# A change to a kernel

A Trainium2 kernel in raw Bass. Each change is traced through the code before it is run; then its result is given, and at the end why.

## The inputs

From the reference program:

~~~python
D_MODEL = 2048
BATCH = 1
SEQ = 256
DEPTH = 1
GMLP_CHUNK = 128
GMLP_GROUPS = 4
GMLP_GROUP_DIM = 128
GMLP_WIDTH = GMLP_GROUPS * GMLP_GROUP_DIM
DN_HEADS = 8
DN_HEAD_DIM = 128
DN_WIDTH = DN_HEADS * DN_HEAD_DIM
DN_CONV = 4
DN_CHUNK = 64
XA_HEADS = 4
XA_HEAD_DIM = 128
XA_WIDTH = XA_HEADS * XA_HEAD_DIM
N_MEM = 256
MIX_WIDTH = GMLP_WIDTH + DN_WIDTH + XA_WIDTH
EPS = 1e-6
SEG_WIDTHS = (GMLP_WIDTH, GMLP_WIDTH, GMLP_WIDTH,
              DN_WIDTH, DN_WIDTH, DN_WIDTH, DN_WIDTH, DN_HEADS, DN_HEADS,
              XA_WIDTH, XA_WIDTH)
IN_WIDTH = sum(SEG_WIDTHS)
SPLIT_POINTS = tuple(sum(SEG_WIDTHS[:i + 1]) for i in range(len(SEG_WIDTHS) - 1))
CHUNK = 64
Q_BLOCK = 2 * CHUNK
HEAD_DIM = 128
SB_HEADS = 8
FOX_HEADS = 8
SB_WIDTH = SB_HEADS * HEAD_DIM
FOX_WIDTH = FOX_HEADS * HEAD_DIM
IN_SPLITS = [SB_WIDTH, SB_WIDTH, SB_WIDTH,
             FOX_WIDTH, FOX_WIDTH, FOX_WIDTH,
             FOX_HEADS,
             D_MODEL, D_MODEL]
PEER_HEADS = 8
def setup_inputs(seed=0):
    out = dict(first_inputs(seed))
    for name, value in second_inputs(seed + 1).items():
        if name != "x":
            out[name + "_2"] = value
    return out
def setup_inputs(seed=0):
    import zlib
    import numpy as np
    out = dict(_drawn_inputs(seed))
    spreads = {}
    factors = {'mem_norm_g': 4.917,
     'norm_mix_gain_2': 2.681,
     'norm_final_gain_2': 7.358,
     'norm_ffn_gain_2': 4.768}
    for name, (base, spread) in spreads.items():
        noise = np.random.default_rng([zlib.crc32(name.encode()), seed]).standard_normal(out[name].shape)
        drawn = base * np.exp(spread * noise) if base else spread * noise
        out[name] = __import__('jax').numpy.asarray(drawn.astype(out[name].dtype))
    for name, factor in factors.items():
        out[name] = (out[name] * factor).astype(out[name].dtype)
    return out
~~~

## The kernel

This version passes the check below. Parts that the changes do not touch are left out, as marked.

~~~python
import concourse.bass as bass
from concourse import mybir
from concourse.alu_op_type import AluOpType as ALU
from contextlib import ExitStack
F32 = mybir.dt.float32
F32R = mybir.dt.float32r
U32 = mybir.dt.uint32
ACT = mybir.ActivationFunctionType
AX = mybir.AxisListType.X
P = 128
D = 2048
KT = D // P
S = 256
TT = S // P
EPS = 1e-6
SCALE = float(P) ** -0.5
NEG_INF = -1e30
DN_HEADS = 8
HEADS = 8
XA_HEADS = 4
GROUPS = 4
CHUNK = 64
CHUNKS = S // CHUNK
LEVELS = 6
TAPS = 4
TOPK = 16
RING = 4
HALF = KT // 2
ONEHOTS = 16
GATE_GROUPS = (1, 1, 2) * 4
KV_UNITS, IN_UNITS, OUT_UNITS, IN2_UNITS, BR_UNITS = 8, 52, KT, 80, KT // 2 * 2
EXPERT_CHUNKS = 8
CHUNK_UNITS = 2 * KT
U_KV = 0
U_IN = U_KV + KV_UNITS
U_OUT = U_IN + IN_UNITS
U_IN2 = U_OUT + OUT_UNITS
U_BR = U_IN2 + IN2_UNITS
U_OUT2 = U_BR + BR_UNITS
U_Q = U_OUT2 + OUT_UNITS
U_EXP = U_Q + OUT_UNITS
U_END = U_EXP + EXPERT_CHUNKS * CHUNK_UNITS
AHEAD = 3
IDENT, ONES, TRI_LE, TRI_LT, TRI_GT, C64_LE, C64_GT, IOTA, LEVEL0 = range(9)
NCONST = LEVEL0 + LEVELS
G_MEM, G_LN, G_FINAL, G_MIX, G_FFN, G_OUT = range(6)
def shape_constants():
    import numpy as np
    a, b = np.arange(P)[:, None], np.arange(P)[None, :]
    same = (a // CHUNK) == (b // CHUNK)
    rows = [a == b, a >= 0 * b, a <= b, a < b, a > b, same & (a <= b), same & (a > b), 0 * a + b]
    for lev in range(LEVELS):
        s = 1 << lev
        rows.append((a // (2 * s) == b // (2 * s)) & (a // s < b // s))
    return np.ascontiguousarray(np.stack([(r + 0 * b).astype(np.float32) for r in rows], 1))
def expert_order():
    order = [("up", e) for e in range(AHEAD)] + [("down", 0)]
    for e in range(AHEAD, EXPERT_CHUNKS):
        order += [("up", e), ("down", e - AHEAD + 1)]
    return order + [("down", e) for e in range(EXPERT_CHUNKS - AHEAD + 1, EXPERT_CHUNKS)]
ORDER = expert_order()
def first_unit(kind, e):
    return U_EXP + KT * ORDER.index((kind, e))
class Chain:
    def __init__(self, eng, sem):
        self.eng, self.sem, self.n, self.steps = eng, sem, 0, 0
    def __call__(self, ins):
        ins.then_inc(self.sem, 1)
        self.n = self.n + 1
        self.steps += 1
        self.eng.wait_ge(self.sem, self.n)
    def loop(self, start, end, per, body):
        base, s0 = self.n, self.steps
        with self.eng.Fori(start, end) as i:
            self.n = i * per + (base - start * per)
            body(i)
        assert self.steps - s0 == per, (self.steps - s0, per)
        self.n = base + (end - start) * per
def program(nc, ap, out, g_dram):
    ctx = ExitStack()
    with ctx:
        base = [16512]
        def at(name, shape, off, dt=F32):
            return nc.alloc_sbuf_tensor_at(name, shape, dt, offset=off)
        def take(nbytes):
            off = base[0]
            base[0] += (nbytes + 31) // 32 * 32
            assert base[0] <= 229344, base[0]
            return off
        def sem(name):
            return ctx.enter_context(nc.semaphore(name))
        K = 1024
# ... lines 93 to 95 left out
        X = at("X", [P, KT, S], take(16 * K))
        o_T = take(16 * K)
# ... lines 98 to 105 left out
        wab_lo = at("wab_lo", [P, KT, 24], take(KT * 24 * 4), F32R)
        small = at("small", [P, 48], take(192))
        rstd = at("rstd", [P, S], take(S * 4))
        o_A = base[0]
        A = lambda k: o_A + int(k * K)
        def c(n):
            return cst[:, n, :]
        ab_bias, a_log, f_bias, eps = small[:, 16:32], small[:, 32:40], small[:, 40:48], small[:, 9:10]
        ident = c(IDENT)
        ones = c(ONES)
        mixed = at("mixed", [P, KT, S], A(0))
        qkv = at("qkv", [P, 24, S], A(16))
        cq = at("cq", [P, XA_HEADS, S], A(40))
        gv = at("gv", [P, GROUPS, S], A(44))
# ... lines 120 to 125 left out
        wab = at("wab", [P, KT, 24], A(44))
        mvf = at("mvf", [P, XA_HEADS, S], A(32))
        xa_p = at("xa_p", [P, 8, S], o_T)
        xa_pt = at("xa_pt", [P, XA_HEADS, TT, S], o_T + 8 * K)
        vt = at("vt", [P, GROUPS, TT, P], o_T)
        vsq = at("vsq", [P, GROUPS, S], o_T + 4 * K)
        wst = at("wst", [P, GROUPS, P], A(60))
        bs_row = at("bs_row", [1, GROUPS * P], A(62))
        mean = at("mean", [P, S], o_T + 12 * K)
        kbg = at("kbg", [P, 16, P], o_hi)
        kd = at("kd", [P, 16, P], o_hi + 8 * K)
        at_ = at("at_", [P, 16, P], o_lo)
        ait = at("ait", [P, 16, P], o_lo + 8 * K)
        pt = at("pt", [P, 16, P], o_T)
        qt = at("qt", [P, 16, P], o_T + 8 * K)
        dec = at("dec", [P, 16, P], A(40))
        xt = at("xt", [P, 16, P], A(48))
        expr = at("expr", [P, 8, S], A(48))
        st = at("st", [P, 8, P], A(48))
        vn = at("vn", [P, 8, P], A(52))
        odn = at("odn", [P, 8, S], o_lo)
        vb = at("vb", [P, 16, P], A(32))
        kcd = at("kcd", [P, 16, P], A(24))
        sm = A(64.5)
        nx = at("nx", [P, 16], sm)
        rs = at("rs", [P, 16], sm + 64)
        gbt = at("gbt", [P, TT, 2, 8], sm + 128)
        gcol = at("gcol", [P, TT, 2, 8], sm + 256)
        ecol = at("ecol", [P, TT, 2, 8], sm + 384)
        bex = at("bex", [P, TT, 8], sm + 512)
        gc8 = at("gc8", [8, S], sm + 640)
        bt8 = at("bt8", [8, S], sm + 640 + K)
        ab16 = at("ab16", [16, S], sm + 640)
        egl = at("egl", [P, 8, CHUNKS], sm + 640 + 2 * K)
        splus = at("splus", [P, TT, 8], sm + 768 + 2 * K)
        decay = at("decay", [P, 8], sm + 832 + 2 * K)
        qk_sq = [at("k_sq", [P, 8, S], o_lo), at("q_sq", [P, 8, S], o_hi)]
        qk_rs = [at("k_rs", [P, 8, S], o_lo + 8 * K), at("q_rs", [P, 8, S], o_hi + 8 * K)]
        qa = at("qa", [P, 8, S], o_T)
        ka = at("ka", [P, 8, S], o_T + 8 * K)
        va = at("va", [P, 8, S], A(0))
        qb = at("qb", [P, 8, S], A(8))
# ... lines 168 to 205 left out
        banks = ctx.enter_context(nc.psum_tensor("banks", [P, 8, 512], F32))
        unit_ps = banks[:, 0:2, :]
        ps = banks[:, 2:8, :]
        psf = ps.rearrange("p b n -> p (b n)")
        ps_a = banks[:, 4:8, :].rearrange("p b n -> p (b n)")
# ... lines 211 to 220 left out
        def sg(name):
            if name not in signals:
                signals[name] = sem(name)
            return signals[name]
        def gated(e):
            up = hid_upper if e < EXPERT_CHUNKS - 2 else (xhi, xlo)[e % 2]
            return up, hid_lower[e % 3]
        def pq(g):
            two = banks[:, 6:8, :] if g % 2 == 0 else banks[:, 0:2, :]
            return two[:, 0, :], two[:, 1, :]
        block = ctx.enter_context(nc.Block())
        @block.sync
        def _(sp):
# ... lines 234 to 237 left out
            sp.dma_start(wab[:], ap["w_abf"]).then_inc(cst_in, 16)
            sp.dma_start(small[:, 0:1], ap["dn_g"]).then_inc(cst_in, 16)
            sp.dma_start(small[:, 1:9], ap["gmlp_ln"]).then_inc(cst_in, 16)
            sp.dma_start(small[:, 16:48], ap["head_rows"]).then_inc(cst_in, 16)
            sp.dma_start(X[:], ap["x"]).then_inc(x_ld, 16)
            def load(src, u0, i, j):
                lead = i * 8 + (2 * (u0 + j) - 6)
                if not (isinstance(lead, int) and lead <= 0):
                    sp.wait_ge(lo_ready, lead)
                n = i * RING + j
                sp.dma_start(raw[:, j, :, :].rearrange("p k m -> p (k m)"),
                             src[bass.ds(n, 1)].rearrange("a p n -> p (a n)")).then_inc(raw_in[j], 16)
            def stream(src, n, u0, first=0):
                with sp.Fori(first, n // RING) as i:
                    for j in range(RING):
                        load(src, u0, i, j)
# ... lines 254 to 271 left out
        def _(pool):
            def lower(n):
                with pool.Fori(0, n) as i:
                    for j in range(RING):
                        for h in range(2):
                            s = (2 * j + h) % 4
                            pool.wait_ge(hi_ready, i * 8 + (2 * j + h + 1))
                            pool.tensor_tensor(wlo[:, s, :, :], raw[:, j, h * HALF:(h + 1) * HALF, :],
                                               whi[:, s, :, :].bitcast(F32), ALU.subtract).then_inc(lo_ready, 1)
            lower(U_END // RING)
        @block.scalar
        def _(act):
            step = Chain(act, a_chain)
            def conv_unit(i, u0, d):
                j = d % RING
                act.wait_ge(raw_in[j], i * 16 + 16 * ((u0 + d) // RING + 1))
                for h in range(2):
                    lead = i * 8 + (2 * (u0 + d) + h - 3)
                    if not (isinstance(i, int) and lead <= 0):
                        act.wait_ge(pe_half, lead)
                    act.activation(whi[:, (2 * j + h) % 4, :, :], raw[:, j, h * HALF:(h + 1) * HALF, :],
                                   ACT.Copy).then_inc(hi_ready, 1)
            def segment(u0, n, body=None, first=False, after=None):
                def run(i):
                    for j in range(RING):
                        if u0 + j + 1 < U_END or not isinstance(i, int):
                            conv_unit(i, u0, j + 1)
                        if body:
                            body(i, j, u0)
                        if after and j in after:
                            after[j]()
                if after:
                    assert n == RING
                    return run(0)
                if first:
                    run(0)
                with act.Fori(1 if first else 0, n // RING) as i:
                    run(i)
            def into(dst, func):
                def body(i, j, u0):
                    act.wait_ge(pe_half, i * 8 + (2 * (u0 + j) + 2))
                    act.activation(dst[:, bass.ds(i * RING + j, 1), :], unit_ps[:, j % 2:j % 2 + 1, 0:S], func
                                   ).then_inc(evac[j % 2], 1)
                return body
            def wait_units(u):
                act.wait_ge(evac[0], u // 2)
                act.wait_ge(evac[1], u // 2)
            def norm_squares(n, src):
                for q in range(4):
                    act.activation(T16[:, 4 * q:4 * q + 4, :], src[:, 4 * q:4 * q + 4, :], ACT.Square).then_inc(norm_sq, 1)
            def residual_segment(n, u0):
                segment(u0, 8)
                for q in range(4):
                    act.wait_ge(evac[0], (u0 + 4 * q + 4) // 2)
                    act.wait_ge(evac[1], (u0 + 4 * q + 4) // 2)
                    act.activation(T16[:, 4 * q:4 * q + 4, :], X[:, 4 * q:4 * q + 4, :], ACT.Square).then_inc(norm_sq, 1)
                    if q < 1 or (q < 2 and u0 + KT < U_END):
                        segment(u0 + 8 + 4 * q, 4)
                    elif q == 1:
                        segment(u0 + 12, 4, after={3: lambda: None})
            def rsqrt_of(dst, sums, n):
                step(act.activation(dst, sums, ACT.Ln, scale=1.0 / n, bias=eps))
                return act.activation(dst, dst, ACT.Exp, scale=-0.5)
            def norm_root(n):
                act.wait_ge(norm_sum, n + 1)
                if n == 0:
                    act.wait_ge(sg("eps_set"), 1)
                rsqrt_of(rstd[:], psf[:, 0:S], D).then_inc(norm_std, 1)
            def upper(ready, src=T16):
                for q in range(4):
                    act.wait_ge(*ready[q])
                    act.activation(xhi[:, 4 * q:4 * q + 4, :], src[:, 4 * q:4 * q + 4, :], ACT.Copy).then_inc(lin_hi, 1)
# ... lines 344 to 372 left out
            def conv_quad(i):
                for j in range(RING):
                    conv_unit(i, U_IN + 28, j + 1)
                    if not (isinstance(i, int) and j == 0):
                        act.wait_ge(conv_y, i * 4 + j)
                        act.activation(qkv[:, bass.ds(i * RING + (j - 1), 1), :], ycv[:, (j + 1) % 2:(j + 1) % 2 + 1, :], ACT.Silu
                                       ).then_inc(conv_used, 1)
# ... lines 380 to 382 left out
            act.wait_ge(conv_y, 24)
            act.activation(qkv[:, 23, :], ycv[:, 1, :], ACT.Silu).then_inc(conv_used, 1)
            wait_units(U_OUT)
            for w in range(2):
                act.activation(qk_sq[w][:], qkv[:, 8 - 8 * w:16 - 8 * w, :], ACT.Square).then_inc(sg("qk_sq"), 1)
            def qk_ln(r):
                act.wait_ge(sg("qk_ss"), r + 1)
                act.activation(qk_rs[r // 2][:, 4 * (r % 2):4 * (r % 2) + 4, :].rearrange("p h n -> p (h n)"),
                               unit_ps.rearrange("p b n -> p (b n)"), ACT.Ln, bias=eps).then_inc(sg("qk_ln"), 1)
            def qk_exp(w):
                act.wait_ge(sg("qk_ln"), 2 * w + 2)
                act.activation(qk_rs[w][:], qk_rs[w][:], ACT.Exp, scale=-0.5).then_inc(sg("qk_rs"), 1)
# ... lines 395 to 401 left out
            act.wait_ge(sg("ln_centred"), 1)
            act.activation(vsq[:], gv[:], ACT.Square).then_inc(sg("ln_sq"), 1)
            qk_ln(2)
            act.wait_ge(sg("ln_sqsum"), 1)
            rsqrt_of(rstd[:], psf[:, 1536:1536 + S], GROUPS * P).then_inc(sg("ln_std"), 1)
            qk_ln(3)
            qk_exp(1)
            act.wait_ge(sg("dec_arg"), 16)
            act.activation(expr[:].rearrange("p h n -> p (h n)"), ps_a, ACT.Exp).then_inc(sg("exp_row"), 1)
            act.activation(dec[:], dec[:], ACT.Exp).then_inc(sg("dec_exp"), 1)
            for g in range(4):
                act.wait_ge(sg("inv_p0"), g + 1)
                act.activation(pt[:, 4 * g:4 * g + 4, :].rearrange("p a n -> p (a n)"), ps[:, g, :], ACT.Copy
                               ).then_inc(sg("inv_upd"), 1)
            with act.Fori(1, LEVELS) as lev:
                for g in range(4):
                    act.wait_ge(sg("inv_x"), lev * 4 + (g - 3))
                    act.activation(xt[:, 4 * g:4 * g + 4, :].rearrange("p a n -> p (a n)"), ps[:, g, :], ACT.Copy
                                   ).then_inc(sg("inv_xc"), 1)
            act.wait_ge(sg("kcd_mm"), 1)
            act.activation(kcd[:].rearrange("p a n -> p (a n)"), psf[:, 0:2048], ACT.Copy, scale=-1.0).then_inc(sg("kcd"), 1)
            act.wait_ge(sg("odn_full"), 1)
            act.activation(pt[:], odn[:].rearrange("p h (t n) -> p (h t) n", t=2), ACT.Square).then_inc(sg("odn_sq"), 1)
            act.wait_ge(sg("odn_ss"), 1)
            rsqrt_of(qt[:].rearrange("p a n -> p (a n)"), ps_a, P).then_inc(sg("odn_std"), 1)
            upper([(sg("mixed_done"), 1)] * 4, mixed)
            residual_segment(2, U_OUT)
            norm_root(2)
            act.wait_ge(sg("x2_done"), 1)
            norm_squares(3, X)
            norm_root(3)
            upper([(lin_src, 8 + q + 1) for q in range(4)])
            segment(U_IN2, 16, into(sga, ACT.Sigmoid))
            segment(U_IN2 + 16, 16, into(sgb, ACT.Sigmoid))
            act.wait_ge(sg("f_in"), 1)
            step(act.activation(fl[:], fcol[:], ACT.Abs))
            step(act.activation(fl[:], fl[:], ACT.Exp, scale=-1.0))
            act.activation(fl[:], fl[:], ACT.Ln, bias=1.0).then_inc(sg("f_ln"), 1)
            segment(U_IN2 + 32, 48)
            act.wait_ge(sg("sb_z"), 1)
            flat_a = za[:].rearrange("p h n -> p (h n)")
            flat_b = zb[:].rearrange("p h n -> p (h n)")
            step(act.activation(flat_a, psf[:, 0:3072], ACT.Abs))
            step(act.activation(flat_a, flat_a, ACT.Exp, scale=-1.0))
# ... lines 446 to 449 left out
            for n in range(16):
                src = flat_a[:, n * P:(n + 1) * P] if n < 8 else flat_a[:, 1024 + (n - 8) * S:1024 + (n - 7) * S]
                act.activation(src, src, ACT.Exp, bias=nfx[:, n:n + 1], accum_out=rfx[:, n:n + 1]).then_inc(sg("fx_exp"), 1)
            upper([(sg("fx_done"), 1)] * 4)
            segment(U_BR, BR_UNITS)
            upper([(sg("merged"), KT // 2)] * 4, sga)
            residual_segment(4, U_OUT2)
            norm_root(4)
            upper([(lin_src, 12 + q + 1) for q in range(4)])
            segment(U_Q, OUT_UNITS)
            def gather(g16):
                b = g16 % 2
                if g16 >= 2:
                    act.wait_ge(sg(f"gate_store{b}"), g16 // 2 * 16)
                for q in range(4):
                    act.wait_ge(sg("gate_mm"), g16 * 16 + (4 * q + 4))
                    act.activation(gst[:, b, :, 4 * q:4 * q + 4].rearrange("p e t -> p t e"),
                                   ps[:, q, :].rearrange("p (t e) -> p t e", t=4), ACT.Copy).then_inc(sg("gate_out"), 1)
                act.wait_ge(sg("gate_out"), g16 * 4 + 4)
                act.dma_start(g_dram[g16],
                              gst[:, b, :, :].rearrange("p e t -> p (e t)")).then_inc(sg(f"gate_store{b}"), 16)
            def load_gates(e):
                if e:
                    act.wait_ge(sg("gates_used"), 4 * e)
                else:
                    for b in range(2):
                        act.wait_ge(sg(f"gate_store{b}"), 8 * 16)
                act.dma_start(gch[:], g_dram[:, :, e * (KT * 16):(e + 1) * (KT * 16)].rearrange("g p n -> p g n")
                              ).then_inc(sg("gate_in"), 16)
            def exp_gates():
                act.wait_ge(sg("gate_arg"), 1)
                g3 = picks[:, :, 2, :]
                act.activation(g3, g3, ACT.Exp).then_inc(sg("gate_exp"), 1)
# ... lines 483 to 523 left out
        def _(dve):
            step = Chain(dve, v_chain)
            def norm(n, src, gain, dst, low=None, done=None):
                dve.wait_ge(norm_std, n + 1)
                for k in range(KT):
                    ins = dve.scalar_tensor_tensor(dst[:, k, :], src[:, k, :], gains[:, gain, k:k + 1], rstd[:],
                                                   ALU.mult, ALU.mult)
                    if done is None and k % 4 == 3:
                        ins.then_inc(lin_src, 1)
                        if k == 11:
                            lower_half(low, 0)
                if done is not None:
                    ins.then_inc(done, 1)
                else:
                    lower_half(low, 1)
            def lower_half(n, half, src=T16):
                for q in (2 * half, 2 * half + 1):
                    dve.wait_ge(lin_hi, 4 * n + q + 1)
                    dve.tensor_tensor(xlo[:, 4 * q:4 * q + 4, :], src[:, 4 * q:4 * q + 4, :],
                                      xhi[:, 4 * q:4 * q + 4, :].bitcast(F32), ALU.subtract).then_inc((lin_lo, lin_lo2)[half], 1)
            def lower(n, src=T16):
                lower_half(n, 0, src)
                lower_half(n, 1, src)
            def segment(u0, n, body):
                with dve.Fori(0, n // RING) as i:
                    for j in range(RING):
                        dve.wait_ge(pe_half, i * 8 + (2 * (u0 + j) + 2))
                        body(i, j).then_inc(evac[j % 2], 1)
            def blk(t, i, j):
                return t[:, bass.ds(i * RING + j, 1), :]
            def into(dst, scale=None):
                def body(i, j):
                    src = unit_ps[:, j % 2:j % 2 + 1, 0:S]
                    if scale is None:
                        return dve.tensor_copy(blk(dst, i, j), src)
                    return dve.tensor_scalar(blk(dst, i, j), src, scale, None, ALU.mult)
                return body
            def add_to_x(i, j):
                return dve.tensor_tensor(blk(X, i, j), unit_ps[:, j % 2:j % 2 + 1, 0:S], blk(X, i, j), ALU.add)
# ... lines 563 to 594 left out
            def conv(i):
                for j in range(RING):
# ... lines 597 to 605 left out
                    for k in range(1, TAPS):
# ... lines 607 to 609 left out
                        else:
                            ins.then_inc(conv_y, 1)
            conv(0)
            step.loop(1, 6, 12, conv)
            f3 = lambda t: t[:].rearrange("p a n -> p (a n)")
            sc4 = psf[:, 1024:3072].rearrange("p (n m) -> p n m", m=S)
            dve.wait_ge(sg("xa_scores"), 1)
            dve.tensor_reduce(nx[:, 0:8], sc4, AX, ALU.max, negate=True).then_inc(sg("xa_max"), 1)
            dve.wait_ge(sg("xa_exp"), 8)
            step(dve.reciprocal(rs[:, 0:8], rs[:, 0:8]))
# ... lines 620 to 635 left out
            for g in range(GROUPS):
                ins = dve.tensor_scalar(gv[:, g, :], gv[:, g, :], small[:, 1 + g:2 + g], small[:, 5 + g:6 + g], ALU.mult, ALU.add)
            ins.then_inc(sg("ln_out"), 1)
            dve.wait_ge(sg("qk_rs"), 2)
            dve.scalar_tensor_tensor(kq[1], qk_rs[1][:], SCALE, kq[1], ALU.mult, ALU.mult).then_inc(sg("qk_scaled"), 1)
# ... lines 641 to 655 left out
            for t in range(TT):
# ... lines 657 to 660 left out
                else:
                    ins.then_inc(sg("k_tok"), 1)
            dve.wait_ge(sg("dec_exp"), 1)
            step(dve.tensor_tensor(dec[:], dec[:], c(C64_LE).unsqueeze(1).broadcast_to([P, 16, P]), ALU.mult))
            dve.wait_ge(sg("kk"), 1)
            dve.tensor_tensor(f3(at_), ps_a, f3(dec), ALU.mult).then_inc(sg("kk_out"), 1)
            dve.wait_ge(sg("v_dt"), 1)
            for t in range(TT):
                ins = dve.tensor_tensor(v4(vb)[:, :, t, :], pk[:, :, t, :], gbt[:, t, 1, :].unsqueeze(2).broadcast_to([P, 8, P]), ALU.mult)
                if t == 0:
                    step(ins)
                else:
                    ins.then_inc(sg("v_tok"), 1)
            dve.wait_ge(sg("qk"), 1)
            dve.tensor_tensor(f3(ait), ps_a, f3(dec), ALU.mult).then_inc(sg("qk_out"), 1)
            dve.wait_ge(sg("exp_row"), 1)
            step(dve.tensor_copy(egl[:], expr[:].rearrange("p h (c n) -> p h c n", n=CHUNK)[:, :, :, CHUNK - 1]))
            qf = qkv[:, 0:8, :].rearrange("p h n -> p (h n)")
            step(dve.tensor_tensor(qf, qf, expr[:].rearrange("p h n -> p (h n)"), ALU.mult))
            dve.wait_ge(sg("beta_bc"), 1)
# ... lines 681 to 683 left out
            for g in range(4):
                step(dve.tensor_tensor(flat4(at_, g), ps_b[:, g * 512:(g + 1) * 512], flat4(at_, g), ALU.mult))
                step(dve.tensor_tensor(four(dec, g), four(at_, g), c(LEVEL0).unsqueeze(1).broadcast_to([P, 4, P]), ALU.mult))
                dve.tensor_tensor(four(qt, g), ident.unsqueeze(1).broadcast_to([P, 4, P]), four(dec, g), ALU.subtract).then_inc(sg("inv_q0"), 1)
            dve.wait_ge(sg("inv_q0"), 4)
            for g in range(4):
                dve.tensor_tensor(four(dec, g), four(at_, g), c(LEVEL0 + 1).unsqueeze(1).broadcast_to([P, 4, P]), ALU.mult).then_inc(sg("inv_a"), 1)
            def level(lev, last=False):
                if not last:
                    for g in range(4):
                        m = cst[:, bass.ds(lev + (LEVEL0 + 1), 1), :].broadcast_to([P, 4, P])
                        dve.wait_ge(sg("inv_x"), lev * 4 + (g - 3))
                        dve.tensor_tensor(four(dec, g), four(at_, g), m, ALU.mult).then_inc(sg("inv_a"), 1)
                for g in range(4):
                    dve.wait_ge(sg("inv_pq"), lev * 4 + (g - 3))
                    step(dve.tensor_tensor(flat4(pt, g), flat4(pt, g), pq(g)[0], ALU.subtract))
                    dve.tensor_tensor(flat4(qt, g), flat4(qt, g), pq(g)[1], ALU.subtract).then_inc(sg("inv_upd"), 1)
            step.loop(1, LEVELS - 1, 4, level)
            level(LEVELS - 1, last=True)
            for cch in range(CHUNKS):
                po = CHUNK * (cch % 2)
                pr = slice(po, po + CHUNK)
                dve.wait_ge(sg("vnew_mm"), cch + 1)
                dve.tensor_copy(vn[pr].rearrange("p h n -> p (h n)"), psf[pr, 0:1024]).then_inc(sg("vnew"), 1)
                dve.wait_ge(sg("o_mm"), cch + 1)
                ins = dve.tensor_copy(odn[:, :, cch * CHUNK:(cch + 1) * CHUNK], ps[:, 2, :].rearrange("p (h n) -> p h n", h=8))
                ins.then_inc(sg("odn_full") if cch == CHUNKS - 1 else sg("o_out"), 1)
                if cch < CHUNKS - 1:
                    dve.wait_ge(sg("ds_mm"), cch + 1)
                    if cch == 0:
                        dve.tensor_copy(st[:].rearrange("p h n -> p (h n)"), psf[:, 1536:2560]).then_inc(sg("state"), 1)
                    else:
                        for h in range(8):
                            ins = dve.scalar_tensor_tensor(st[:, h, :], st[:, h, :], egl[:, h, cch:cch + 1],
                                                           psf[:, 1536 + h * P:1536 + (h + 1) * P], ALU.mult, ALU.add)
                        ins.then_inc(sg("state"), 1)
            dve.wait_ge(sg("odn_std"), 1)
            of = odn[:].rearrange("p h n -> p (h n)")
            ob = mixed[:, 4:12, :].rearrange("p h n -> p (h n)")
            step(dve.scalar_tensor_tensor(of, of, small[:, 0:1], f3(qt), ALU.mult, ALU.mult))
            dve.tensor_tensor(ob, ob, of, ALU.mult).then_inc(sg("mixed_done"), 1)
            lower(2, mixed)
            segment(U_OUT, OUT_UNITS, add_to_x)
            norm(2, X, G_FINAL, X, done=sg("x2_done"))
            dve.wait_ge(sg("x2_done"), 1)
            norm(3, X, G_MIX, T16, 3)
            dve.wait_ge(lin_lo2, 8)
            dve.wait_ge(sg("f_mm"), 1)
            dve.tensor_copy(f8[:], psf[0:8, 0:S]).then_inc(sg("f_row"), 1)
            dve.wait_ge(sg("f_t"), 1)
            dve.tensor_tensor(fcol[:], psf[:, S:S + 16].rearrange("p (a n) -> p a n", a=TT),
                              f_bias.unsqueeze(1).broadcast_to([P, TT, 8]), ALU.add).then_inc(sg("f_in"), 1)
            dve.wait_ge(sg("f_ln"), 1)
            dve.scalar_tensor_tensor(fcol[:], fcol[:], 0.0, fl[:], ALU.min, ALU.subtract).then_inc(sg("f_col"), 1)
            segment(U_IN2 + 32, 8, into(qa, SCALE))
            segment(U_IN2 + 40, 8, into(ka))
            dve.wait_ge(sg("cumf_mm"), 1)
            step(dve.tensor_scalar(ft8[:], psf[0:8, 1024:1024 + S], -1.0, None, ALU.mult))
            dve.tensor_copy(cf8[:], psf[0:8, 1024:1024 + S]).then_inc(sg("cumf"), 1)
# ... lines 743 to 772 left out
            step(dve.tensor_reduce(nfx[:, 0:8], l0(fa), AX, ALU.max, negate=True))
            dve.tensor_reduce(nfx[:, 8:16], fa[:, 1024:3072].rearrange("p (h n) -> p h n", h=8), AX, ALU.max, negate=True).then_inc(sg("fx_max"), 1)
            dve.wait_ge(sg("fx_exp"), 16)
            step(dve.reciprocal(rfx[:], rfx[:]))
# ... lines 777 to 800 left out
            def top16(vals, idx, src):
                work = rest[:, 0:src.shape[-1]]
                step(dve.max(vals[:, 0:8], src))
                step(dve.max_index(idx[:, 0:8], vals[:, 0:8], src))
                step(dve.match_replace(work, vals[:, 0:8], src, -3.0e38))
                step(dve.max(vals[:, 8:16], work))
                step(dve.max_index(idx[:, 8:16], vals[:, 8:16], work))
            scf = sc[:].rearrange("p t a n -> p (t a n)")
            for n in range(8):
                dve.wait_ge(sg("key_scores"), n + 1)
                dve.tensor_copy(scf[:, n * 512:(n + 1) * 512], ps[:, n % 6, :]).then_inc(sg("key_out"), 1)
            dve.wait_ge(sg("key_out"), 8)
            heads = lambda t: t.rearrange("p (h k) -> p h k", h=8)
            for t in range(TT):
# ... lines 815 to 837 left out
                if t == TT - 1:
                    ins.then_inc(sg("gate_arg"), 1)
                else:
                    step(ins)
# ... lines 842 to 853 left out
            def onehots(g16):
                for b8 in range(0, ONEHOTS, 8):
                    if not isinstance(g16, int):
                        dve.wait_ge(sg("gate_mm"), g16 * ONEHOTS + (b8 + 8 - ONEHOTS))
                    row = sel[:, 1:2, bass.ds(g16 * ONEHOTS + b8, 8)].rearrange("p a n -> p (a n)")
                    dve.tensor_tensor(oh2[:, b8:b8 + 8, :], c(IOTA).unsqueeze(1).broadcast_to([P, 8, P]),
                                      row.unsqueeze(2).broadcast_to([P, 8, P]), ALU.is_equal).then_inc(sg("oh2"), 1)
                    for b in range(b8, b8 + 8):
                        col = lambda a: sel[:, a, bass.ds(g16 * ONEHOTS + b, 1)]
                        dve.tensor_scalar(oh1[:, b, :], c(IOTA), col(0), col(2), ALU.is_equal, ALU.mult).then_inc(sg("oh"), 1)
# ... lines 864 to 866 left out
            def gate_quarter(e, q):
# ... lines 868 to 882 left out
                step(dve.tensor_copy(upper[:, ks, :], h))
                dve.tensor_tensor(lower_[:, ks, :], h, upper[:, ks, :].bitcast(F32), ALU.subtract).then_inc(sg("hid_lo"), 1)
            for e in range(EXPERT_CHUNKS):
                u0 = first_unit("down", e)
# ... lines 887 to 899 left out
        def _(pe):
            def mm(o, lhsT, rhs, start=True, stop=True, **k):
                return nc.tensor.matmul(o, lhsT, rhs, start=start, stop=stop, **k)
            def unit_body(u, j, hi, lo, par, paired=False, ready=None):
                s0 = (2 * j) % 4
                o = unit_ps[:, j % 2, :]
                if not (isinstance(par, int) and par == 0):
                    pe.wait_ge(evac[j % 2], par)
                for h in range(2):
# ... lines 909 to 924 left out
                    z.then_inc(pe_half, 1)
            def segment(u0, n, paired=False, hi=xhi, lo=xlo, ready=None):
                first = int(ready is not None)
                for j in range(2 * first):
                    unit_body(u0, j, hi, lo, u0 // 2, paired, ready)
                with pe.Fori(first, n // 2) as i:
                    for j in range(2):
                        unit_body(i * 2 + u0, j, hi, lo, i + u0 // 2, paired)
            def norm_sums(n, quarters=range(4)):
                for q in quarters:
                    pe.wait_ge(norm_sq, 4 * n + q + 1)
                    for k in range(4 * q, 4 * q + 4):
                        z = mm(psf[:, 0:S], ones, T16[:, k, :], k == 0, k == KT - 1)
                if q == 3:
                    z.then_inc(norm_sum, 1)
            def residual_segment(n, u0, hi=xhi, lo=xlo, ready=None):
                segment(u0, 12, False, hi, lo, ready)
                norm_sums(n, (0, 1))
                segment(u0 + 12, 4, False, hi, lo)
                norm_sums(n, (2, 3))
            def tr(o, i, idn=None):
                return nc.tensor.transpose(o, i, ident if idn is None else idn)
# ... lines 947 to 956 left out
            def narrow(col, n, done):
                for k in range(KT):
                    mm(psf[0:n, 0:S], wab_hi[:, k, col:col + n], xhi[:, k, :], k == 0, False)
                    mm(psf[0:n, 0:S], wab_hi[:, k, col:col + n], xlo[:, k, :], False, False)
                    z = mm(psf[0:n, 0:S], wab_lo[:, k, col:col + n], xhi[:, k, :], False, k == KT - 1)
                z.then_inc(done, 1)
            def by_token(rows, n, done):
                for t in range(TT):
                    z = tr(psf[:, S + t * n:S + (t + 1) * n], rows[:, t * P:(t + 1) * P], ident[0:n, 0:n])
                z.then_inc(done, 1)
# ... lines 967 to 983 left out
            def qk_ss(r):
                pe.wait_ge(sg("qk_sq"), r // 2 + 1)
                if r:
                    pe.wait_ge(sg("qk_ln"), r)
                for h in range(4):
                    z = mm(ps_b[:, h * S:(h + 1) * S], ones, qk_sq[r // 2][:, 4 * (r % 2) + h, :])
                z.then_inc(sg("qk_ss"), 1)
# ... lines 991 to 1040 left out
            def rows(dst, src, done):
                for h in range(8):
                    z = mm(dst[:, h * S:(h + 1) * S], ident[0:8, h:h + 1].to_broadcast([8, P]), src[:, :])
                z.then_inc(done, 1)
# ... lines 1045 to 1051 left out
            for n in range(16):
                kk = qkv[:, 8 + n // 2, (n % 2) * P:(n % 2 + 1) * P]
                z = mm(ps_a[:, n * P:(n + 1) * P], kk, kk)
            z.then_inc(sg("kk"), 1)
            pe.wait_ge(sg("kk_out"), 1)
            for n in range(16):
                sl = slice((n % 2) * P, (n % 2 + 1) * P)
                z = mm(ps_a[:, n * P:(n + 1) * P], qkv[:, 8 + n // 2, sl], qkv[:, n // 2, sl])
            z.then_inc(sg("qk"), 1)
            pe.wait_ge(sg("v_tok"), 1)
            rows(ps_b, bt8, sg("beta_bc"))
            for g in range(4):
                if g == 0:
                    pe.wait_ge(sg("inv_q0"), 4)
                for n in range(4 * g, 4 * g + 4):
                    z = tr(ps[:, g, (n % 4) * P:(n % 4 + 1) * P], qt[:, n, :])
                z.then_inc(sg("inv_p0"), 1)
            pe.wait_ge(sg("inv_upd"), 4)
            with pe.Fori(1, LEVELS) as lev:
                for g in range(4):
                    pe.wait_ge(sg("inv_a"), lev * 4 + (g - 3))
                    pe.wait_ge(sg("inv_upd"), lev * 4 + (g - 3))
                    for n in range(4 * g, 4 * g + 4):
                        z = mm(ps[:, g, (n % 4) * P:(n % 4 + 1) * P], dec[:, n, :], pt[:, n, :])
                    z.then_inc(sg("inv_x"), 1)
                for g in range(4):
                    pe.wait_ge(sg("inv_xc"), lev * 4 + (g - 3))
                    if g >= 2:
                        pe.wait_ge(sg("inv_upd"), lev * 4 + (g - 1))
                    for n in range(4 * g, 4 * g + 4):
                        mm(pq(g)[0][:, (n % 4) * P:(n % 4 + 1) * P], qt[:, n, :], xt[:, n, :])
                    for n in range(4 * g, 4 * g + 4):
                        z = mm(pq(g)[1][:, (n % 4) * P:(n % 4 + 1) * P], xt[:, n, :], qt[:, n, :])
                    z.then_inc(sg("inv_pq"), 1)
            pe.wait_ge(sg("inv_upd"), LEVELS * 4)
            for n in range(16):
                z = mm(psf[:, n * P:(n + 1) * P], kbg[:, n, :], qt[:, n, :])
            z.then_inc(sg("kcd_mm"), 1)
            pe.wait_ge(sg("kcd"), 1)
            for cch in range(CHUNKS):
                t, po = cch // 2, CHUNK * (cch % 2)
                pr = slice(po, po + CHUNK)
                if cch:
                    pe.wait_ge(sg("state"), cch)
                for h in range(8):
                    o = psf[pr, h * P:(h + 1) * P]
                    z = mm(o, qt[pr, 2 * h + t, pr], vb[pr, 2 * h + t, :], True, cch == 0)
                    if cch:
                        z = mm(o, kcd[:, 2 * h + t, pr], st[:, h, :], False, True)
                z.then_inc(sg("vnew_mm"), 1)
                pe.wait_ge(sg("vnew"), cch + 1)
                if cch:
                    pe.wait_ge(sg("o_out"), cch)
                for h in range(8):
                    o = ps[:, 2, h * CHUNK:(h + 1) * CHUNK]
                    if cch:
                        mm(o, st[:, h, :], qkv[:, h, cch * CHUNK:(cch + 1) * CHUNK], True, False)
                    z = mm(o, vn[pr, h, :], ait[pr, 2 * h + t, pr], cch == 0, True)
                z.then_inc(sg("o_mm"), 1)
                if cch < CHUNKS - 1:
                    for h in range(8):
                        z = mm(psf[:, 1536 + h * P:1536 + (h + 1) * P], kd[pr, 2 * h + t, :], vn[pr, h, :])
                    z.then_inc(sg("ds_mm"), 1)
            pe.wait_ge(sg("odn_sq"), 1)
            for h in range(8):
                z = mm(psf[:, 1024 + h * S:1024 + (h + 1) * S], ones, pt[:, 2 * h:2 * h + 2, :].rearrange("p a n -> p (a n)"))
            z.then_inc(sg("odn_ss"), 1)
            residual_segment(2, U_OUT, ready=2)
            norm_sums(3)
            segment(U_IN2, 16, ready=3)
            narrow(16, 8, sg("f_mm"))
            segment(U_IN2 + 16, 16)
            pe.wait_ge(sg("f_row"), 1)
            by_token(f8, 8, sg("f_t"))
            segment(U_IN2 + 32, 16)
            pe.wait_ge(sg("f_col"), 1)
            mm(psf[0:8, 1024:1024 + P], fcol[:, 0, :], c(TRI_LE))
            mm(psf[0:8, 1024 + P:1024 + S], fcol[:, 0, :], ones, True, False)
            mm(psf[0:8, 1024 + P:1024 + S], fcol[:, 1, :], c(TRI_LE), False, True).then_inc(sg("cumf_mm"), 1)
            segment(U_IN2 + 48, 32)
            def wait_units(u):
                pe.wait_ge(evac[0], u // 2)
                pe.wait_ge(evac[1], u // 2)
            wait_units(U_BR)
            pe.wait_ge(sg("cumf"), 1)
            def values_by_token(v, done):
                for n in range(16):
                    z = tr(psf[:, n * P:(n + 1) * P], v[:, n // 2, (n % 2) * P:(n % 2 + 1) * P])
                z.then_inc(done, 1)
            def weighted_values(w, done):
                for h in range(HEADS):
                    mm(psf[:, h * S:(h + 1) * S], vtk[:, h, 0, :], w[:, h * S:(h + 1) * S], True, False)
                    z = mm(psf[:, h * S + P:(h + 1) * S], vtk[:, h, 1, :], w[:, 2048 + h * P:2048 + (h + 1) * P], False, True)
                z.then_inc(done, 1)
            fa, fb = (t[:].rearrange("p h n -> p (h n)") for t in (za, zb))
# ... lines 1147 to 1152 left out
            for h in range(HEADS):
                later = fa[:, 2048 + h * P:2048 + (h + 1) * P]
                mm(psf[:, h * S:(h + 1) * S], c(TRI_GT), fa[:, h * S:(h + 1) * S], True, False)
                mm(psf[:, h * S + P:(h + 1) * S], ones, later, False, True)
            for h in range(HEADS):
# ... lines 1158 to 1195 left out
            def transpose_picks():
                pe.wait_ge(sg("picked"), TT)
                for t in range(TT):
                    for a in range(3):
                        z = tr(psf[:, 2048 + (4 * t + a) * P:2048 + (4 * t + a + 1) * P], picks[:, t, a, :])
                z.then_inc(sg("picks_t"), 1)
            def gates(g16):
                for q in range(4):
                    if g16:
                        pe.wait_ge(sg("gate_out"), g16 * 4 + (q - 3))
                    if q % 2 == 0:
                        pe.wait_ge(sg("oh2"), g16 * 2 + (q // 2 + 1))
                    for b in range(4 * q, 4 * q + 4):
                        pe.wait_ge(sg("oh"), g16 * 16 + (b + 1))
                        mm(ps[:, q, (b % 4) * P:(b % 4 + 1) * P], oh2[:, b, :], oh1[:, b, :]).then_inc(sg("gate_mm"), 1)
            for kind, e in ORDER:
                u0 = first_unit(kind, e)
# ... lines 1213 to 1229 left out
def kernel(**inputs):
# ... lines 1231 to 1233 left out
    def units(w):
        k, n = w.shape
        return w.reshape(k // P, P, n // P, P).transpose(2, 1, 0, 3).reshape(n // P, P, k)
    def features(x):
        return x.T.reshape(KT, P, S).transpose(1, 0, 2)
    def column(v):
        return v.reshape(-1, P).T
# ... lines 1241 to 1252 left out
    small = np.stack([x["dn_dt_bias"][0], np.zeros(8, np.float32), x["dn_a_log"][0], x["b_forget_2"][0]])
# ... lines 1254 to 1278 left out
    ap = {k: nc.dram_tensor(f"in_{k}", v.shape, mybir.dt.from_np(v.dtype), kind="ExternalInput").ap() for k, v in arrays.items()}
    out = nc.dram_tensor("out", (P, KT, S), F32, kind="ExternalOutput").ap()
    g_dram = nc.dram_tensor("gates", (16, P, P * 16), F32, kind="Internal").ap()
# ... lines 1282 to 1286 left out
~~~

## The check

Each version is built for the chip and then run in the instruction-level simulator with its race detector on. The run must end, and the outputs must be finite and agree with the reference within bounds. A version can fail by a data race, a semaphore race, a deadlock, NaN or inf, wrong values, a read of memory that it has not written, or a refusal by the build. The simulator fills memory that was never written with NaN and refuses most reads of bytes that still belong to an earlier tile. The race detector takes semaphore waits and drains, with what follows from them, as order. Queue order serves between TensorE's matmuls and transposes, except in the row-tile case below; on another engine it does not order a compute instruction's write after an earlier compute instruction's read, whatever the distance. It also counts as data races, when nothing orders them, two engines on one PSUM bank and 32-partition quadrant, reads included; two matmuls from different row tiles of one tiling mode into one bank and quadrant; and two Pool instructions in which different Q7 cores both read or both write the same 16 partitions, the cores being counted from each operand's start partition. A wait on an engine's compute instruction covers its earlier compute instructions. Most reads of SBUF or PSUM bytes last written under another tensor's name are refused, padding included.

## Change 1, to the kernel above

~~~diff
--- before.py
+++ after.py
@@ -144,6 +144,8 @@
         st = at("st", [P, 8, P], A(48))
         vn = at("vn", [P, 8, P], A(52))
         odn = at("odn", [P, 8, S], o_lo)
+        odn_sq = at("odn_sq", [P, 8, S], o_T)
+        odn_rs = at("odn_rs", [P, 8, S], A(40))
         vb = at("vb", [P, 16, P], A(32))
         kcd = at("kcd", [P, 16, P], A(24))
         sm = A(64.5)
@@ -420,11 +422,13 @@
                                    ).then_inc(sg("inv_xc"), 1)
             act.wait_ge(sg("kcd_mm"), 1)
             act.activation(kcd[:].rearrange("p a n -> p (a n)"), psf[:, 0:2048], ACT.Copy, scale=-1.0).then_inc(sg("kcd"), 1)
-            act.wait_ge(sg("odn_full"), 1)
-            act.activation(pt[:], odn[:].rearrange("p h (t n) -> p (h t) n", t=2), ACT.Square).then_inc(sg("odn_sq"), 1)
-            act.wait_ge(sg("odn_ss"), 1)
-            rsqrt_of(qt[:].rearrange("p a n -> p (a n)"), ps_a, P).then_inc(sg("odn_std"), 1)
-            upper([(sg("mixed_done"), 1)] * 4, mixed)
+            for cch in range(CHUNKS):
+                cols = slice(cch * CHUNK, (cch + 1) * CHUNK)
+                act.wait_ge(sg("o_out"), cch + 1)
+                act.activation(odn_sq[:, :, cols], odn[:, :, cols], ACT.Square).then_inc(sg("odn_sq"), 1)
+                act.wait_ge(sg("odn_ss"), cch + 1)
+                rsqrt_of(odn_rs[:, :, cols], ps[:, 5, :].rearrange("p (h n) -> p h n", h=8), P).then_inc(sg("odn_rs"), 1)
+            upper([(sg("mixed_done"), CHUNKS)] * 4, mixed)
             residual_segment(2, U_OUT)
             norm_root(2)
             act.wait_ge(sg("x2_done"), 1)
@@ -700,14 +704,17 @@
                     dve.tensor_tensor(flat4(qt, g), flat4(qt, g), pq(g)[1], ALU.subtract).then_inc(sg("inv_upd"), 1)
             step.loop(1, LEVELS - 1, 4, level)
             level(LEVELS - 1, last=True)
+            def finish(cch):
+                cols = slice(cch * CHUNK, (cch + 1) * CHUNK)
+                o, gate = odn[:, :, cols], mixed[:, 4:12, cols]
+                dve.wait_ge(sg("odn_rs"), cch + 1)
+                step(dve.scalar_tensor_tensor(o, o, small[:, 0:1], odn_rs[:, :, cols], ALU.mult, ALU.mult))
+                dve.tensor_tensor(gate, gate, o, ALU.mult).then_inc(sg("mixed_done"), 1)
             for cch in range(CHUNKS):
                 po = CHUNK * (cch % 2)
                 pr = slice(po, po + CHUNK)
                 dve.wait_ge(sg("vnew_mm"), cch + 1)
                 dve.tensor_copy(vn[pr].rearrange("p h n -> p (h n)"), psf[pr, 0:1024]).then_inc(sg("vnew"), 1)
-                dve.wait_ge(sg("o_mm"), cch + 1)
-                ins = dve.tensor_copy(odn[:, :, cch * CHUNK:(cch + 1) * CHUNK], ps[:, 2, :].rearrange("p (h n) -> p h n", h=8))
-                ins.then_inc(sg("odn_full") if cch == CHUNKS - 1 else sg("o_out"), 1)
                 if cch < CHUNKS - 1:
                     dve.wait_ge(sg("ds_mm"), cch + 1)
                     if cch == 0:
@@ -717,11 +724,12 @@
                             ins = dve.scalar_tensor_tensor(st[:, h, :], st[:, h, :], egl[:, h, cch:cch + 1],
                                                            psf[:, 1536 + h * P:1536 + (h + 1) * P], ALU.mult, ALU.add)
                         ins.then_inc(sg("state"), 1)
-            dve.wait_ge(sg("odn_std"), 1)
-            of = odn[:].rearrange("p h n -> p (h n)")
-            ob = mixed[:, 4:12, :].rearrange("p h n -> p (h n)")
-            step(dve.scalar_tensor_tensor(of, of, small[:, 0:1], f3(qt), ALU.mult, ALU.mult))
-            dve.tensor_tensor(ob, ob, of, ALU.mult).then_inc(sg("mixed_done"), 1)
+                dve.wait_ge(sg("o_mm"), cch + 1)
+                dve.tensor_copy(odn[:, :, cch * CHUNK:(cch + 1) * CHUNK], ps[:, 2, :].rearrange("p (h n) -> p h n", h=8)
+                                ).then_inc(sg("o_out"), 1)
+                if cch:
+                    finish(cch - 1)
+            finish(CHUNKS - 1)
             lower(2, mixed)
             segment(U_OUT, OUT_UNITS, add_to_x)
             norm(2, X, G_FINAL, X, done=sg("x2_done"))
@@ -1088,6 +1096,11 @@
                 z = mm(psf[:, n * P:(n + 1) * P], kbg[:, n, :], qt[:, n, :])
             z.then_inc(sg("kcd_mm"), 1)
             pe.wait_ge(sg("kcd"), 1)
+            def out_sums(cch):
+                pe.wait_ge(sg("odn_sq"), cch + 1)
+                if cch:
+                    pe.wait_ge(sg("odn_rs"), cch)
+                mm(ps[:, 5, :], ones, odn_sq[:, :, cch * CHUNK:(cch + 1) * CHUNK]).then_inc(sg("odn_ss"), 1)
             for cch in range(CHUNKS):
                 t, po = cch // 2, CHUNK * (cch % 2)
                 pr = slice(po, po + CHUNK)
@@ -1100,7 +1113,12 @@
                         z = mm(o, kcd[:, 2 * h + t, pr], st[:, h, :], False, True)
                 z.then_inc(sg("vnew_mm"), 1)
                 pe.wait_ge(sg("vnew"), cch + 1)
+                if cch < CHUNKS - 1:
+                    for h in range(8):
+                        z = mm(psf[:, 1536 + h * P:1536 + (h + 1) * P], kd[pr, 2 * h + t, :], vn[pr, h, :])
+                    z.then_inc(sg("ds_mm"), 1)
                 if cch:
+                    out_sums(cch - 1)
                     pe.wait_ge(sg("o_out"), cch)
                 for h in range(8):
                     o = ps[:, 2, h * CHUNK:(h + 1) * CHUNK]
@@ -1108,14 +1126,7 @@
                         mm(o, st[:, h, :], qkv[:, h, cch * CHUNK:(cch + 1) * CHUNK], True, False)
                     z = mm(o, vn[pr, h, :], ait[pr, 2 * h + t, pr], cch == 0, True)
                 z.then_inc(sg("o_mm"), 1)
-                if cch < CHUNKS - 1:
-                    for h in range(8):
-                        z = mm(psf[:, 1536 + h * P:1536 + (h + 1) * P], kd[pr, 2 * h + t, :], vn[pr, h, :])
-                    z.then_inc(sg("ds_mm"), 1)
-            pe.wait_ge(sg("odn_sq"), 1)
-            for h in range(8):
-                z = mm(psf[:, 1024 + h * S:1024 + (h + 1) * S], ones, pt[:, 2 * h:2 * h + 2, :].rearrange("p a n -> p (a n)"))
-            z.then_inc(sg("odn_ss"), 1)
+            out_sums(CHUNKS - 1)
             residual_segment(2, U_OUT, ready=2)
             norm_sums(3)
             segment(U_IN2, 16, ready=3)
~~~

### Trace

1. The hunks, in order.
- Allocation: `odn_sq` [128, 8, 256] fp32 at `o_T`, `odn_rs` of the same shape at `A(40)`.
- ScalarE: a loop over four chunks replaces the whole-tensor norm. It waits on `o_out` and `odn_ss`, increments `odn_sq` and `odn_rs`, and reads `ps[:, 5, :]`. `upper` now waits for `mixed_done` 4.
- VectorE: new `finish(cch)`, waiting on `odn_rs`, incrementing `mixed_done`.
- VectorE: the `odn` copy moves behind the state update and always increments `o_out`; `odn_full` and `odn_std` go.
- TensorE: new `out_sums`, one matmul into `ps[:, 5, :]`.
- TensorE: the `ds_mm` matmuls move ahead of the `o_mm` matmuls, with `out_sums(cch - 1)` between them.
- TensorE: the old sums go; `out_sums(3)` ends the loop.

2. Bytes. `odn_sq` takes 8 × 256 × 4 = 8 KiB per partition, `o_T` to `o_T + 8K`: exactly `pt`, ending where `qt` starts. `pt` is last read by the level matmuls and the VectorE subtraction. TensorE waits `inv_upd` 24 before `kcd_mm`, and ScalarE waits `kcd_mm` 1 before its loop, so the Square follows those reads. `odn_rs` takes `A(40)` to `A(48)`: exactly `dec`, ending where `st` starts. `dec` is last read by the `inv_x` matmuls, earlier on TensorE than `kcd_mm`. Each chunk's columns are written under the new names before `out_sums` and `finish` read them. No `take` grows.

3. Banks. `ps = banks[:, 2:8, :]`, so `psf[pr, 0:1024]` is banks 2 and 3, `ps[:, 2, :]` is bank 4, `psf[:, 1536:2560]` is banks 5 and 6, `ps[:, 5, :]` is bank 7. Is bank 7 free? Its earlier reader is the `pq(g)[1]` subtraction for even g, covered by `inv_upd` 24. `out_sums(c)` waits `odn_rs` c, raised by the Exp that follows the Ln reading bank 7 for chunk c − 1. The Ln of chunk c waits `odn_ss` c + 1. Bank 7 alternates cleanly. The output is 512 fp32 columns, one bank, from a moving operand [128, 8, 64] whose dim 0 is the partition.

4. Deadlock? Trip 0: TensorE raises `vnew_mm` 1, VectorE `vnew` 1, TensorE `ds_mm` 1 and `o_mm` 1, VectorE `state` 1 and `o_out` 1, ScalarE `odn_sq` 1. Trip 1: TensorE raises `vnew_mm` 2, `ds_mm` 2, then `out_sums(0)` finds `odn_sq` 1 and raises `odn_ss` 1; ScalarE raises `odn_rs` 1; `o_mm` 2 follows `o_out` 1; VectorE raises `o_out` 2 and runs `finish(0)`. Trip 3 has no `ds_mm`; `out_sums(2)` needs `odn_sq` 3 and `odn_rs` 2, both available; `out_sums(3)` needs `odn_sq` 4 from `o_out` 4. Final counts: `o_out`, `odn_sq`, `odn_ss`, `odn_rs`, `mixed_done` all 4. Each has one incrementing engine. `rsqrt_of` and `step` in unrolled Python code advance their chain counters normally. No cycle forms.

5. The state `st`. TensorE reads it in `mm(o, st[:, h, :], qkv[:, h, cch * CHUNK:(cch + 1) * CHUNK], True, False)` for cch ≥ 1, inside the group that ends in `o_mm`. VectorE rewrites it in `dve.scalar_tensor_tensor(st[:, h, :], st[:, h, :], egl[...], ...)` for cch = 1 and 2. In the passing code two lines ordered the write after the read: VectorE waited `o_mm` cch + 1 first, and `ds_mm` was raised after the `o_mm` matmuls. Does anything still order them?

Trip 0: the copy into `st` waits `ds_mm` 1; TensorE reads no `st` in trip 0, and waits `state` 1 before trip 1. Safe.

Trip 1: VectorE has waited `vnew_mm` 2, `o_mm` 1 and `ds_mm` 2. `ds_mm` 2 is raised by a matmul that now precedes `out_sums(0)` and the eight `st` reads. It covers the `vnew_mm` read `mm(o, kcd[...], st[:, h, :])` only. `dve.wait_ge(sg("o_mm"), cch + 1)` now stands after the update. On the other side, TensorE's waits before the reads are `state` 1, `vnew` 2, `odn_sq` 1, `o_out` 1, none of which follows the trip 1 update (`state` 2). The read of `st[:, 0, :]` and its write are unordered in both directions. Trip 2 repeats this with `ds_mm` 3. Trip 3 has no update. The accesses race on SBUF `A(48)` to `A(52)`, and where the update wins, chunk 1's output uses the state that already includes chunk 1.

6. Row tiles. The moved `mm(psf[:, 1536 + ...], kd[pr, ...], vn[pr, h, :])` contracts over partitions 0 to 63 in trip 0 and 64 to 127 in trip 1, into banks 5 and 6. Trip 1's follow `state` 1, which follows `ds_mm` 1 and the VectorE read of those banks. The `o_mm` groups into bank 4 from different row tiles are separated by `o_out` cch. The Trainium skill, "PSUM — Partial Sum Buffer", leaves synchronisation between row tiles on one bank to software; these waits supply it.

7. `vn`. VectorE writes `vn[pr]` in trip 2 over trip 0's partitions after `vnew_mm` 3, which is later on TensorE than both readers in trip 0. Banks 2 and 3 are rewritten in trip c + 1 after TensorE has waited `vnew` c + 1. Both hold as before.

8. `odn` and `finish`. The copy of chunk c reads bank 4 after `o_mm` c + 1. ScalarE's Square of chunk c waits `o_out` c + 1, which also orders the VectorE copy before `finish(c)` through `odn_rs` c + 1. The in-place scale in `finish(c)` follows the Square's read by the same chain. Chunks use disjoint columns. `step` separates the scale from the gate product. Both SBUF inputs start at partition 0. Value: the column sum over 128 partitions divided by `P`, as before.

9. After the loop. `upper` waits `mixed_done` 4 before writing `xhi`; if `xhi` sits on `o_hi`, the readers of `kbg` and `kd` precede `o_mm` 4, hence `mixed_done` 4. `lower(2, mixed)` writes `xlo` after `lin_hi`, which follows `mixed_done` 4, covering `odn` and `ait`. The allocations of `xhi`, `xlo` and `T16` are left out. If `T16` lies at `o_T`, its next Square follows `mixed_done` 4, which follows `odn_ss` 4 and so the last read of `odn_sq`. `norm_sums` writes bank 2, last read before `vnew` 4.

10. Weighing. Space, operands, counts and the new bank 7 traffic close. The one fault is step 5: the trip 1 update of `st` against TensorE's reads of `st` for the output matmuls. The missing order is structural, so the detector should report it on any schedule, during chunk 1 and before outputs are compared. Wrong values would be only its later consequence. The forecast is a data race on `st`.

Verdict before the run: it fails with a data race (chance of passing: 3 in 100).

### Result

The version failed with a data race.

~~~text
RaceCondition: Single-core race (core 0)
WRITE(st_91) without proper synchronization with prior op READ(st_91) which is PE instruction #3460, but this WRITE is only synchronized with PE instructions through #3458.
Prior Instruction I-7480 :  PE Matmult wait:S[o_out]>=1 out=[dt.float32@banks_set+2048:[[4096, 128], [1, 64]]] in=[dt.float32@qkv_64_set+64:[[6144, 128], [1, 64]], dt.float32@st_91_set:[[1024, 128], [1, 128]]] start_tensor_calc=True stop_tensor_calc=False tile_size=(128, 128) tile_position=(0, 0) 
Current Instruction I-4009 : DVE TensorScalarPtr wait:S[ds_mm]>=2 out=[dt.float32@st_91_set:[[1024, 128], [1, 128]]] in=[dt.float32@st_91_set:[[1024, 128], [1, 128]], dt.float32@egl_107_set+1:[[32, 128], [1, 1]], dt.float32@banks_set+2560:[[4096, 128], [1, 128]]] op0=AluOpType.mult reverse0=False op1=AluOpType.add reverse1=False apply_transpose=False is_tensor_scalar_addr=False is_scalar_tensor_tensor=True is_tensor_tensor_scan=False negate_second_output=False 
~~~

## Trying a fix

Step 5 found this fault: I-7480 is TensorE's chunk 1 read of `st`, #3460, and I-4009 is VectorE's update, ordered only through #3458 by `ds_mm` 2. The repair needs `o_mm` `cch + 1` before each in-place update; trip 0's copy needs none.

~~~diff
--- before.py
+++ after.py
@@ -721,4 +721,5 @@
                         dve.tensor_copy(st[:].rearrange("p h n -> p (h n)"), psf[:, 1536:2560]).then_inc(sg("state"), 1)
                     else:
+                        dve.wait_ge(sg("o_mm"), cch + 1)
                         for h in range(8):
                             ins = dve.scalar_tensor_tensor(st[:, h, :], st[:, h, :], egl[:, h, cch:cch + 1],
~~~

The last output matmul of a chunk raises `o_mm`, so the wait covers every read of `st` in trips 1 and 2. No cycle arises: `o_mm` 2 needs `o_out` 1 and `odn_sq` 1, and `o_mm` 3 needs `o_out` 2, `odn_sq` 2 and `odn_rs` 1, all raised without the waiting update. No count or byte changes. The remaining risk is a hidden second fault in the chunked norm or the left-out lines; a pass is likely. Chance of passing: 90 in 100.

The patched version passed the check.

The pass confirms that the added `o_mm` wait cures the fault in the simulator; the patched version was not run on a chip. With one `st`, the order is needed. It gives up the overlap of the updates in trips 1 and 2 with their own chunk's output matmuls; the chunked norm stays. The loop covers both updates, so no other place needs mending. No hunk was tested alone.

## Why change 1 failed

The rule comes from the check: across engines only waits and drains, with what follows from them, order a write after an earlier read. Before the change VectorE's `o_mm` wait stood ahead of the update, and `ds_mm` was raised after the output matmuls.

A chip would be exposed too: the Trainium skill, "Trainium Architecture — The Big Picture", says engines synchronise only through semaphores, so an early update would feed chunk 1's output a state that already includes chunk 1 (not run).

The trace in hindsight. The trace's forecast was right, and step 5 decided it. Step 9 rested on the left-out allocations of `xhi`, `xlo` and `T16`. The patched version adds only one wait, so its run settles those doubts, and the bank 7 and row-tile traffic of steps 3 and 6, for the simulator. The repeat in chunk 2 that step 5 described was never reported, since the failing run stopped at chunk 1; the added wait orders that update as well.

To carry over. When a change moves an instruction that raises a semaphore earlier on its engine, or moves a wait later on the consuming engine, list every read that the old position covered and check that each later write to those bytes is still ordered after the last such read, by a wait or a drain or by what follows from them.
